# A change to a kernel

A Trainium2 kernel in raw Bass. Each change is traced through the code before it is run; then its result is given, and at the end why.

## The inputs

From the reference program:

~~~python
D_MODEL = 1024
BATCH = 1
SEQ = 256
DEPTH = 1
CHUNK = 128
N_SGU_GROUPS = 8
SGU_WIDTH = D_MODEL
SGU_GROUP_DIM = SGU_WIDTH // N_SGU_GROUPS
N_HEADS = 8
HEAD_DIM = 128
ATTN_WIDTH = N_HEADS * HEAD_DIM
Q_BLOCK = 128
D_FF = -(-8 * D_MODEL // (3 * 256)) * 256
EPS = 1e-6
_IN_SIZES = (SGU_WIDTH, SGU_WIDTH, ATTN_WIDTH, ATTN_WIDTH, ATTN_WIDTH, D_MODEL, D_MODEL, N_HEADS)
IN_WIDTH = sum(_IN_SIZES)
IN_SPLITS = tuple(int(s) for s in np.cumsum(_IN_SIZES)[:-1])
GRID_W = 64
N_MEM = 256
HEAD_DIM_2 = 64
MIX_WIDTH = D_MODEL
POOL_WIDTH = MIX_WIDTH // 4
POOL_WINDOWS = (2, 4, 8, 16)
POOL_GROUP = POOL_WIDTH // len(POOL_WINDOWS)
MLSTM_WIDTH = MIX_WIDTH // 4
MLSTM_HEADS = MLSTM_WIDTH // HEAD_DIM_2
MLSTM_CHUNK = 128
MLSTM_CONV = 5
ATTN_Q_WIDTH = MIX_WIDTH // 2
ATTN_Q_HEADS = ATTN_Q_WIDTH // HEAD_DIM_2
ATTN_KV_HEADS = ATTN_Q_HEADS // 4
ATTN_KV_WIDTH = ATTN_KV_HEADS * HEAD_DIM_2
ROPE_THETA = 10000.0
IN_COLS = sum(IN_SPLITS_2)
CA_HEADS = 4
N_EXPERTS = 16
def setup_inputs(seed=0):
    out = dict(first_inputs(seed))
    for name, value in second_inputs(seed + 1).items():
        if name != "x":
            out[name + "_2"] = value
    return out
def setup_inputs(seed=0):
    import zlib
    import numpy as np
    out = dict(_drawn_inputs(seed))
    spreads = {}
    factors = {'norm_mix_g_2': 2.904,
     'pool_scale_2': 4.181,
     'mlstm_norm_g_2': 6.765,
     'q_norm_g_2': 8.0,
     'k_norm_g_2': 8.0,
     'norm_mem_g_2': 8.0,
     'norm_ffn_g_2': 3.372}
    for name, (base, spread) in spreads.items():
        noise = np.random.default_rng([zlib.crc32(name.encode()), seed]).standard_normal(out[name].shape)
        drawn = base * np.exp(spread * noise) if base else spread * noise
        out[name] = jnp.asarray(drawn.astype(out[name].dtype))
    for name, factor in factors.items():
        out[name] = (out[name] * factor).astype(out[name].dtype)
    return out
~~~

## The kernel

This version passes the check below. Parts that the changes do not touch are left out, as marked.

~~~python
from contextlib import ExitStack
import concourse.bass as bass
from concourse import mybir
F32 = mybir.dt.float32
F32R = mybir.dt.float32r
U8 = mybir.dt.uint8
U32 = mybir.dt.uint32
ACT = mybir.ActivationFunctionType
ALU = mybir.AluOpType
AX = mybir.AxisListType
P = 128
T = 256
D = 1024
KD = 8
UNIT = 2048
NSPLIT = 4
NRAW = 3
NCON = 1072
EPS = 1e-6
NEG = -1e30
class Line:
    def __init__(self, sem):
        self.sem = sem
        self.ops = []
    def do(self, fn, after):
        self.ops.append((fn, [t for t in after if t is not None]))
        return self, len(self.ops) - 1
class Load:
    def __init__(self, sem, value):
        self.sem = sem
        self.value = value
def emit(lines, engines):
    wanted = set()
    for line in lines:
        for _, after in line.ops:
# ... lines 36 to 44 left out
    def program(line):
        def run(eng):
            seen = {}
            for i, (fn, after) in enumerate(line.ops):
                for t in after:
                    sem, value = (t.sem, t.value) if isinstance(t, Load) else (t[0].sem, counts[id(t[0]), t[1]])
                    if seen.get(id(sem), 0) < value:
                        eng.wait_ge(sem, value)
                        seen[id(sem)] = value
                ins = fn(eng)
                if (id(line), i) in wanted:
                    ins.then_inc(line.sem, 1)
        return run
    for line, register in zip(lines, engines):
        register(program(line))
def program(nc, io, out):
    ctx = ExitStack()
    with ctx:
        build(nc, ctx, io, out)
def build(nc, ctx, io, out):
    def place(name, shape, dt, at):
        with ExitStack() as below:
            if at:
                below.enter_context(nc.sbuf_tensor(name + "_at", [P, at], U8))
            return below.enter_context(nc.sbuf_tensor(name, shape, dt))
    def sem(name):
        return ctx.enter_context(nc.semaphore(name))
    pe, act_l, dve, pool, sp = lines = [Line(sem("s_" + n)) for n in ("pe", "act", "dve", "pool", "sp")]
    def mm(out_, lhsT, rhs, start, stop, *after):
        return pe.do(lambda e: e.matmul(out_, lhsT, rhs, start=start, stop=stop), after)
    def tr(out_, in_, *after):
        return pe.do(lambda e: e.transpose(out_, in_, ident[:, :]), after)
    def act(out_, in_, func, *after, **kw):
        return act_l.do(lambda e: e.activation(out_, in_, func, **kw), after)
    def tt(out_, a, b, op, *after, on=dve):
        return on.do(lambda e: e.tensor_tensor(out_, a, b, op), after)
    def ts(out_, a, s1, s2, op0, op1, *after, on=dve):
        if op1 is None:
            return on.do(lambda e: e.tensor_scalar(out_, a, s1, None, op0=op0), after)
        return on.do(lambda e: e.tensor_scalar(out_, a, s1, s2, op0=op0, op1=op1), after)
    def stt(out_, a, s, b, op0, op1, *after):
        return dve.do(lambda e: e.scalar_tensor_tensor(out=out_, in0=a, scalar=s, in1=b, op0=op0, op1=op1), after)
    def ttr(out_, a, b, scale, init, op0, op1, acc, *after):
        return dve.do(lambda e: e.tensor_tensor_reduce(out_, a, b, scale, init, op0, op1, acc), after)
    def copy(out_, a, *after, on=dve):
        return on.do(lambda e: e.tensor_copy(out_, a), after)
    def scan2(out_, a, b, op0, op1, *after):
        return dve.do(lambda e: e.tensor_tensor_scan(out_, a, b, 0.0, op0, op1), after)
    def reduce(out_, a, op, *after):
        return dve.do(lambda e: e.tensor_reduce(out_, a, AX.X, op), after)
    def scan(out_, a, op, *after):
        return dve.do(lambda e: e.tensor_tensor_scan(out_, a, a, 0.0, op, op), after)
    def power(out_, a, *after):
        n = a.shape[1]
        return pool.do(lambda e: e.tensor_tensor(out_, a, MH[:, 0:n], ALU.pow), [mh, *after])
    def fill(tile, value, *after):
        return pool.do(lambda e: e.memset(tile, value), after)
    def top8(value, place_, table, more, *after):
        m = dve.do(lambda e: e.max(value, table), after)
        i = dve.do(lambda e: e.max_index(place_, value, table), [m])
        return m, i, dve.do(lambda e: e.match_replace(table, value, table, -1.0), [i]) if more else None
    def recip(out_, a, *after):
        return dve.do(lambda e: e.reciprocal(out_, a), after)
    def load(line, dst, src, s, value, *after):
        line.do(lambda e: e.dma_start(dst, src).then_inc(s, 16), after)
        return Load(s, value)
    def at(kb):
        return int(kb * 1024)
    X = place("X", [P, 2, D], F32, 0)
    CON = place("CON", [P, NCON], F32, at(8))
    SM = place("SM", [P, 256], F32, at(13))
    SMALL = at(14)
    BF = place("BF", [P, 1], F32, SMALL)
    GBC = place("GBC", [P, 1], F32, SMALL + 16)
    SGC = place("SGC", [P, 8], F32, SMALL + 320)
    MH = place("MH", [P, 16], F32, SMALL + 352)
    XTH = place("XTH", [P, KD, T], F32R, at(15))
    XTL = place("XTL", [P, KD, T], F32R, at(23))
    RAW = [place(f"RAW{i}", [P, UNIT], F32, at(31 + 8 * i)) for i in range(NRAW)]
    SPH = [place(f"SPH{i}", [P, UNIT], F32R, at(55 + 16 * i)) for i in range(NSPLIT)]
    SPL = [place(f"SPL{i}", [P, UNIT], F32R, at(63 + 16 * i)) for i in range(NSPLIT)]
    XN = place("XN", [P, 2, D], F32, at(119))
    G = [place(f"G{i}", [P, D], F32, at(127 + 4 * i)) for i in range(2)]
    QT = place("QT", [P, 8, T], F32, at(135))
    KT = place("KT", [P, 8, T], F32, at(143))
    VA = place("VA", [P, 2, D], F32, at(151))
    MTH = place("MTH", [P, 8, T], F32R, at(143))
    MTL = place("MTL", [P, 8, T], F32R, at(151))
    TGB = place("TGB", [P, 8, T], F32, at(159))
    TGA = place("TGA", [P, 8, T], F32, at(167))
    WT = place("WT", [P, 8, P], F32, at(175))
    BSP = place("BSP", [P, 8, P], F32, at(179))
    AH = [place(f"AH{i}", [P, T], F32R, at(183 + i)) for i in range(2)]
    SN = [place(f"SN{i}", [P, 384], F32, at(186 + 1.5 * i)) for i in range(2)]
    PR = [place(f"PR{i}", [P, 384], F32, at(189 + 1.5 * i)) for i in range(2)]
    PT = [place(f"PT{i}", [P, 384], F32, at(192 + 1.5 * i)) for i in range(2)]
    TMP = [place(f"TMP{i}", [P, T], F32, at(195 + i)) for i in range(3)]
    GU = [place(f"GU{i}", [P, T], F32, at(197 + i)) for i in range(3)]
    HTH = place("HTH", [P, 8, T], F32R, at(143))
    HTL = place("HTL", [P, 8, T], F32R, at(151))
    MEMH = place("MEMH", [P, KD, T], F32R, at(159))
    MEML = place("MEML", [P, KD, T], F32R, at(167))
    FT = [place(f"FT{i}", [P, T], F32, at(175 + i)) for i in range(4)]
    MEM = place("MEM", [P, 2, D], F32, at(185))
    JUNK = place("JUNK", [P, D], F32, at(203))
    CK = place("CK", [P, 4, T], F32, at(199))
    CV = place("CV", [P, 2, 512], F32, at(203))
    RW = place("RW", [P, KD, 16], F32, at(12.25))
    AG = place("AG", [P, 2, 4, T], F32, at(119))
    QKG = place("QKG", [P, 640], F32, at(127))
    NG = place("NG", [P, T], F32, at(129.5))
    GS = at(130.5)
    CW = place("CW", [P, 4, 5], F32, GS)
    PSC = place("PSC", [P, 2], F32, GS + 80)
    UP = place("UP", [P, 2, T], F32, at(131))
    DT = place("DT", [P, 2, T], F32, at(133))
    CI = place("CI", [P, 4, 260], F32, at(135))
    CO = place("CO", [P, 4, T], F32, at(139.25))
    QK = place("QK", [P, 4, T], F32, at(143.25))
    MV = place("MV", [P, 2, 4, 65], F32, at(147.25))
    MO = place("MO", [P, 2, T], F32, at(149.5))
    AQK = place("AQK", [P, 2, 640], F32, at(151.5))
    AV = place("AV", [P, 2, P], F32, at(156.5))
    CTH = place("CTH", [P, 8, T], F32R, at(15))
    CTL = place("CTL", [P, 8, T], F32R, at(23))
    RT = place("RT", [P, 640], F32, at(175.5))
    QKT = place("QKT", [P, 5, T], F32, at(178))
    EX = [place(f"EX{i}", [P, 384], F32, at(183 + 1.5 * i)) for i in range(4)]
    GWR = place("GWR", [P, D], F32, at(179))
    GWH = place("GWH", [P, D], F32R, at(183))
    GWL = place("GWL", [P, D], F32R, at(187))
    HN = place("HN", [P, 4, 64], F32, at(189))
    HS = place("HS", [P, 2, T], F32, at(190))
    PWB = place("PWB", [P, 2, P], F32, at(192))
    LG = [place(f"LG{i}", [P, T], F32, at(131 + i)) for i in range(2)]
    MT2 = place("MT2", [P, T], F32, at(193))
    BC = place("BC", [P, T], F32, at(194))
    MS = place("MS", [P, T], F32, at(195))
    NAC = place("NAC", [P, 2, P], F32, at(196))
    SP_ = [place(f"SP{i}", [P, 512], F32, at(135 + 2 * i)) for i in range(4)]
    ST_ = [place(f"ST{i}", [P, 512], F32, at(119 + 2 * i)) for i in range(4)]
    CQ = place("CQ", [P, 4, T], F32, at(143))
    QR = place("QR", [P, 2, 512], F32, at(147))
    XQH = place("XQH", [P, KD, T], F32R, at(159))
    XQL = place("XQL", [P, KD, T], F32R, at(167))
    CP = place("CP", [P, 2, 4, T], F32, at(15))
    CPT = place("CPT", [P, 2, 4, T], F32, at(119))
    OTH = place("OTH", [P, 4, T], F32R, at(23))
    OTL = place("OTL", [P, 4, T], F32R, at(27))
    WFR = place("WFR", [P, D], F32, at(131))
    WFH = place("WFH", [P, D], F32R, at(159))
    WFL = place("WFL", [P, D], F32R, at(163))
    CL = place("CL", [P, T], F32R, at(198))
    CR = place("CR", [P, T], F32R, at(199))
    PIOTA = place("PIOTA", [P, 4], F32, SMALL + 416)
    HT = place("HT", [P, KD, T], F32, at(15))
    XS = place("XS", [P, KD, 512], F32, at(15))
    BD = place("BD", [16, 4, 16, 8], F32R, at(23))
    HH = place("HH", [P, 2, D], F32R, at(31))
    HL = place("HL", [P, 2, D], F32R, at(39))
    SEL = place("SEL", [P, 2, 512], F32R, at(47))
    IOTA = place("IOTA", [P, T], F32, at(51))
    AFT = place("AFT", [16, T], F32, at(52))
    IDXU = place("IDXU", [16, 32], U32, at(53))
    IDXF = place("IDXF", [16, 32], F32, at(53) + 128)
    GATE = place("GATE", [16, 32], F32, at(53) + 256)
    AFF = place("AFF", [P, 2, 16], F32, at(53) + 384)
    COLS = place("COLS", [P, 2, 16], F32, at(53) + 512)
    REP = place("REP", [16, 2, 4, 32], F32, at(53.75))
    SG = place("SG", [P, 512], F32, at(31))
    HHT = place("HHT", [P, 4, P], F32, at(33))
    YH = [place(f"YH{i}", [P, T], F32R, at(35 + i)) for i in range(2)]
    YL = [place(f"YL{i}", [P, T], F32R, at(37 + i)) for i in range(2)]
    GT = [place(f"GT{i}", [P, T], F32R, at(39 + i)) for i in range(2)]
    GF = place("GF", [P, D], F32, at(41))
    YG = place("YG", [P, 2, D], F32, at(15))
    SQ = place("SQ", [P, T], F32, at(23))
    RING = [place(f"RING{i}", [P, UNIT], F32, at(55 + 8 * i)) for i in range(19)]
    ONER = place("ONER", [16, P], F32R, at(14.5))
    PB = [ctx.enter_context(nc.psum_tensor(f"PB{i}", [P, 512], F32)) for i in range(8)]
    held = [[] for _ in range(8)]
    ident = CON[:, 0:128]
    MK = CON[:, 128:384]
    MKC = CON[:, 256:384]
    MKF = CON[:, 384:640]
    ROPE = CON[:, 640:896].rearrange("p (w t c) -> p w t c", w=2, t=2)
    ONE = CON[:, 896:1024]
    NEGI = CON[:, 1024:1064]
    HM = CON[:, 1064:1072]
    cols = iter(range(256))
    def small(n=1):
        c = [next(cols) for _ in range(n)]
        return SM[:, c[0]:c[0] + n]
# ... lines 238 to 242 left out
    def gain(i, name, *after):
        gains[i] += 16
        return load(act_l, G[i][:, :], io[name].rearrange("(a n) -> a n", a=1).to_broadcast([P, D]), s_g[i], gains[i], *after)
    def once(dst, src):
        load(act_l, dst, src, s_c, 0)
    def column(name):
        return io[name].rearrange("(n a) -> n a", a=1)
# ... lines 250 to 254 left out
    NU = io["wst"].shape[0]
# ... lines 256 to 260 left out
    def stream_load():
        u = state["loads"]
        if u < NU:
            state["loads"] += 1
            raw_in.append(load(sp, RAW[u % NRAW][:, :], io["wst"][u], s_w[u % NRAW], 16 * (u // NRAW + 1),
                               *raw_free.get(u - NRAW, ())))
# ... lines 267 to 276 left out
        src = RAW[u % NRAW][:, c]
# ... lines 278 to 287 left out
    def bg(n, on_pool=0):
        for i in range(n):
            if not split_piece(pool if i >= n - on_pool else dve):
                return
    def unit(u):
        while len(parts.get(u, ())) < 4:
            assert split_piece(), u
        return SPH[u % NSPLIT], SPL[u % NSPLIT], parts[u]
    def mm3(out_, lh, ll, rh, rl, first, last, *after):
        mm(out_, ll, rh, first, False, *after)
        mm(out_, lh, rl, False, False)
        return mm(out_, lh, rh, False, last)
    def wblock(u, s, bank, ah, al, ready, ahead=2, on_pool=0):
        hi, lo, got = unit(u)
        hv = hi[:, :].rearrange("p (k c) -> p k c", k=KD)
        lv = lo[:, :].rearrange("p (k c) -> p k c", k=KD)
        for k in range(KD):
            after = [got[k // 2], *ready] + (held[bank] if k == 0 else [])
            t = mm3(PB[bank][:, 0:T], hv[:, k, s * P:(s + 1) * P], lv[:, k, s * P:(s + 1) * P],
                    ah[:, k, :], al[:, k, :], k == 0, k == KD - 1, *after)
        if s == 1:
            unit_free[u] = t
        bg(ahead, on_pool)
        return t
    def rpart(u, nk, k0, c0, bank, ah, al, tile, first, last, ready, width=512):
        hi, lo, got = unit(u)
        cw = UNIT // nk
        hv = hi[:, :].rearrange("p (k c) -> p k c", k=nk)
        lv = lo[:, :].rearrange("p (k c) -> p k c", k=nk)
        for k in range(nk):
            x = slice(tile * P, (tile + 1) * P)
            after = [got[(k * cw + c0) // 512], *ready] + (held[bank] if first and k == 0 else [])
            t = mm3(PB[bank][:, 0:width], ah[:, k0 + k, x], al[:, k0 + k, x],
                    hv[:, k, c0:c0 + width], lv[:, k, c0:c0 + width], first and k == 0, last and k == nk - 1, *after)
        return t
    def rk(u, nk, k, xk, bank, ah, al, tile, first, last, *after):
        hi, lo, got = unit(u)
        cw = UNIT // nk
        c = slice(k * cw, k * cw + 512)
        x = slice(tile * P, (tile + 1) * P)
        return mm3(PB[bank][:, :], ah[:, xk, x], al[:, xk, x], hi[:, c], lo[:, c], first, last,
                   got[k * cw // 512], *(held[bank] if first else []), *after)
    def rchunk(u, banks, ah, al, ready):
        ts_ = []
        for t in range(2):
            for i in range(2):
                tok = rpart(u + i, 4, 4 * i, 0, banks[t], ah, al, t, i == 0, i == 1, ready[2 * t + i:2 * t + i + 1])
                if t == 1:
                    unit_free[u + i] = tok
                bg(2)
            ts_.append(tok)
        return ts_
    def rtile(uu, bank_, tile, ready, ahead=2, between=None, xh=XTH, xl=XTL):
        for i in range(2):
            tok = rpart(uu + i, 4, 4 * i, 0, bank_, xh, xl, tile, i == 0, i == 1, ready[i:i + 1])
            if tile == 1:
                unit_free[uu + i] = tok
            bg(ahead)
            if between and i == 0:
                between()
        return tok
    def rsqrt(ms, *after):
        r = small()
        return r, power(r, ms, *after)
    def prenorm(t, g, ready, free=()):
        m = [small(), small()]
        hs = [slice(512 * i, 512 * i + 512) for i in range(2)]
        a = [act(XN[:, t, hs[i]], X[:, t, hs[i]], ACT.Square, ready[i], *free, scale=1.0 / 32, accum_out=m[i]) for i in range(2)]
        d = stt(m[0], m[0], EPS, m[1], ALU.add, ALU.add, *a)
        r, p = rsqrt(m[0], d)
        return [stt(XN[:, t, hs[i]], X[:, t, hs[i]], r, G[g[0]][:, hs[i]], ALU.mult, ALU.mult, p, g[1], ready[i]) for i in range(2)]
    def turn(src, t, ready, banks):
        res = []
        for j in range(2):
            b = banks[j]
            for i in range(4):
                k = 4 * j + i
                w = tr(PB[b][:, i * P:(i + 1) * P], src[:, t, k * P:(k + 1) * P], ready[j], id_in, *held[b])
            res.append(w)
        return res
    def split_turned(t, turned, banks, hi, lo, free, between=None):
        res = []
        x = slice(t * P, (t + 1) * P)
        for j in range(2):
            ps = PB[banks[j]][:, :].rearrange("p (k c) -> p k c", k=4)
            h = act(hi[:, 4 * j:4 * j + 4, x], ps, ACT.Copy, turned[j], *free)
            l = tt(lo[:, 4 * j:4 * j + 4, x], ps, hi[:, 4 * j:4 * j + 4, x].bitcast(F32), ALU.subtract, h, *free)
            held[banks[j]] = [h, l]
            res.append(l)
            if between and j == 0:
                between()
        return res
    junk = [None, None]
    def postnorm(t, yb, g, ready):
        m = [small(), small()]
        hs = [slice(512 * i, 512 * i + 512) for i in range(2)]
        a, q = [], []
        for i in range(2):
            a.append(act(JUNK[:, hs[i]], PB[yb[i]][:, :], ACT.Square, *ready[i], junk[i], scale=1.0 / 32, accum_out=m[i]))
            junk[i] = a[i]
            q.append(tt(XN[:, t, hs[i]], PB[yb[i]][:, :], G[g[0]][:, hs[i]], ALU.mult, a[i], g[1]))
            held[yb[i]] = [q[i]]
        d = stt(m[0], m[0], EPS, m[1], ALU.add, ALU.add, *a)
        r, p = rsqrt(m[0], d)
        return [stt(X[:, t, hs[i]], XN[:, t, hs[i]], r, X[:, t, hs[i]], ALU.mult, ALU.add, p, q[i]) for i in range(2)]
# ... lines 393 to 396 left out
    n1 = prenorm(1, (0, g_mix), [x_in[1]] * 2)
# ... lines 398 to 413 left out
    def bank():
        nb[0] += 1
        return nb[0] % 4
    def forget_weights():
        for q in range(2):
            c = slice(512 * q, 512 * q + 512)
            h = act(WFH[:, c], WFR[:, c], ACT.Copy, con_in)
            l = tt(WFL[:, c], WFR[:, c], WFH[:, c].bitcast(F32), ALU.subtract, h)
        return l
# ... lines 423 to 441 left out
    def fox_factors(h):
        fox["ah", h] = ts(AH[h % 2][:, :], CL[:, :].bitcast(F32), HM[:, h:h + 1], None, ALU.mult, None, *lf, fox.get(("qk", h - 2)))
    def fox_scores(h):
# ... lines 445 to 447 left out
        S = PB[b]
# ... lines 449 to 464 left out
        n1 = ts(PR[i][:, P:384], PR[i][:, P:384], ri[:, 1:2], 0.5, ALU.mult, ALU.mult, r)
        fox["p", h] = (n0, n1)
    def fox_turn(h):
        i = h % 2
        for j in range(3):
            w = tr(PB[6][:, j * P:(j + 1) * P], PR[i][:, j * P:(j + 1) * P], *fox["p", h], *held[6])
        fox["tr", h] = w
        a = act(PT[i][:, :], PB[6][:, 0:384], ACT.Copy, w, fox.get(("pv", h - 2)))
        held[6] = [a]
        fox["pt", h] = a
    def fox_values(h):
        i = h % 2
        mm(PB[7][:, 0:T], VA[:, 0, h * P:(h + 1) * P], PT[i][:, 0:T], True, False, fox["pt", h], *v_ok[h], *held[7])
        w = mm(PB[7][:, P:T], VA[:, 1, h * P:(h + 1) * P], PT[i][:, T:384], False, True)
        fox["pv", h] = w
        c = copy(QT[:, h, :], PB[7][:, 0:T], w, fox["qk", h])
        held[7] = [c]
        yb_ok[h] = c
    def fox_slot(i, lo, hi):
        if lo <= i - 2 < hi:
            fox_values(i - 2)
        if lo <= i - 1 < hi:
            fox_turn(i - 1)
        if lo <= i < hi:
            fox_scores(i)
        if lo <= i < min(hi, 7):
            fox_factors(i + 1)
# ... lines 492 to 547 left out
        nmu, ms = small(), small()
# ... lines 549 to 557 left out
    def sgu(g):
        b = 4 + g % 2
        for c in range(2):
            w = mm(PB[b][:, c * P:(c + 1) * P], XN[:, c, g * P:(g + 1) * P], WT[:, g, :], True, True,
                   vn[c], keep, *(held[b] if c == 0 else []))
        m = stt(TMP[g % 2][:, :].rearrange("p (c t) -> p c t", c=2), PB[b][:, 0:T].rearrange("p (c t) -> p c t", c=2),
                SGC[:, g:g + 1], BSP[:, g, :].unsqueeze(1).to_broadcast([P, 2, P]), ALU.mult, ALU.add, w, con_in,
                mixed.get(g - 2))
        held[b] = [m]
        mixed[g] = stt(TGA[:, g, :], TGA[:, g, :], 1.0, TMP[g % 2][:, :], ALU.add, ALU.mult, tga[g], m)
    LAG = 2
# ... lines 569 to 578 left out
    def spatial(b):
        gu_free[b] = tt(TGA[:, b, :], GU[b % 3][:, :], TGA[:, b, :], ALU.mult, gu[b], mixed[b])
        mt[b] = stt(QT[:, b, :], TGA[:, b, :], 0.5, QT[:, b, :], ALU.mult, ALU.add, gu_free[b], yb_ok[b])
    def to_mixed(b):
        h = act(MTH[:, b, :], QT[:, b, :], ACT.Copy, mt[b], fox["pv", 7])
        mt[b] = tt(MTL[:, b, :], QT[:, b, :], MTH[:, b, :].bitcast(F32), ALU.subtract, h)
# ... lines 585 to 601 left out
    def w_out_tile(t, ah, al, ready, first_unit, done=None):
        res = []
        for n in range(2):
            for k in range(8):
                uu = first_unit + 2 * n + k // 4
                tok = rk(uu, 4, k % 4, k, 4 + 2 * t + n, ah, al, t, k == 0, k == 7, ready[k])
                if k % 4 == 3 and t == 1:
                    unit_free[uu] = tok
                if k % 4 == 3 and n == 0:
                    bg(4 if t else 2)
            res.append([tok])
        return res
# ... lines 614 to 625 left out
    n1 = prenorm(1, (0, g_ffn), x1)
# ... lines 627 to 655 left out
    def wblock_ffn(uu, s, b):
        return wblock(uu, s, b, XTH, XTL, xt)
    def ffn_down(f, uu, kk, tile, nf):
        hi, lo, got = unit(uu)
        x = slice(tile * P, (tile + 1) * P)
        for n in range(2):
            c = slice(kk * D + n * 512, kk * D + (n + 1) * 512)
            b = 4 + 2 * tile + n
            w = mm3(PB[b][:, :], HTH[:, f % 8, x], HTL[:, f % 8, x], hi[:, c], lo[:, c], f == 0, f == 21,
                    got[2 * kk + n], hid["lo", f], *(held[b] if f == 0 else []))
            nf.append(w)
        return w
    def gate_weights():
        for q in range(2):
            c = slice(512 * q, 512 * q + 512)
            h = act(GWH[:, c], GWR[:, c], ACT.Copy, gw_in)
            l = tt(GWL[:, c], GWR[:, c], GWH[:, c].bitcast(F32), ALU.subtract, h)
        return l
# ... lines 674 to 692 left out
    def last_downs(t, between=None):
        for i in range(3):
            if i == 2 and between:
                between()
            for kk in range(2):
                nf = []
                w = ffn_down(16 + 2 * i + kk, u + i, kk, t, nf)
            if t == 1:
                unit_free[u + i] = w
                if i == 0:
                    bg(4)
        return [[nf[0]], [nf[1]]]
# ... lines 705 to 712 left out
    s_c2 = sem("s_c2")
    def once2(dst, src, *after):
        load(act_l, dst, src, s_c2, 0, *after)
    def row(name, n):
        return io[name].rearrange("(a n) -> a n", a=1).to_broadcast([P, n])
# ... lines 718 to 723 left out
    n1 = prenorm(1, (0, g_nmix), x1)
# ... lines 725 to 761 left out
    def rotary(t, wq_, wb_, qb, bb):
        a0 = act(AQK[:, t, 0:512], PB[qb][:, :], ACT.Copy, wq_, ffn_done)
        held[qb] = [a0]
        a1 = act(AQK[:, t, 512:640], PB[bb][:, T:384], ACT.Copy, wb_)
        a2 = act(AV[:, t, :], PB[bb][:, 384:512], ACT.Copy, wb_)
        a3 = act(MO[:, t, :], PB[bb][:, 0:T], ACT.Tanh, wb_, scale=0.5)
        held[bb] = [a1, a2, a3]
        return [a0, a1], a2, a3
# ... lines 770 to 774 left out
        ms, r = small(heads), small(heads)
# ... lines 776 to 792 left out
    def turn_qk(t, x, banks):
        for c in range(5):
            bk = banks[c // 4]
            w = tr(PB[bk][:, (c % 4) * P:(c % 4 + 1) * P], AQK[:, t, c * P:(c + 1) * P], x, *held[bk])
        y = slice(t * P, (t + 1) * P)
        a = act(QKT[:, 0:4, y], PB[banks[0]][:, :].rearrange("p (c x) -> p c x", c=4), ACT.Copy, w, gw_read)
        a2 = act(QKT[:, 4, y], PB[banks[1]][:, 0:P], ACT.Copy, w)
        held[banks[0]] = [a]
        held[banks[1]] = [a2]
        qkt_ok.extend([a, a2])
# ... lines 803 to 816 left out
    def conv_product(b):
        bk = b % 2
        w = wblock(uc + b // 2, b % 2, bk, XTH, XTL, xt, 0)
        conv_in[b] = act(CI[:, b, 2:258], PB[bk][:, 0:T], ACT.Copy, w, edge)
        held[bk] = [conv_in[b]]
    def conv(bs):
        c = [ts(CO[:, b, :], CI[:, b, 0:T], CW[:, b, 0:1], None, ALU.mult, None, conv_in[b], c2_in, edge) for b in bs]
        for j in range(1, 5):
            c = [stt(CO[:, b, :], CI[:, b, j:j + T], CW[:, b, j:j + 1], CO[:, b, :], ALU.mult, ALU.add, ci)
                 for b, ci in zip(bs, c)]
        a = [act(QK[:, b, :], CO[:, b, :], ACT.Tanh, ci, ffn_done, scale=0.5) for b, ci in zip(bs, c)]
        for b, ai in zip(bs, a):
            qk_ok[b] = stt(QK[:, b, :], QK[:, b, :], 1.0, CO[:, b, :], ALU.add, ALU.mult, ai)
# ... lines 830 to 837 left out
    for t in range(2):
        w = tr(PB[7][:, t * P:(t + 1) * P], MT2[:, t * P:(t + 1) * P], mt, *held[7])
    pt = PB[7][:, 0:T].rearrange("p (t c) -> p t c", t=2)
    nac = copy(NAC[:, :, 0:64], pt[:, :, 0:64], w)
# ... lines 842 to 858 left out
    ct = {}
    def to_concat(k, src, ready):
        h = act(CTH[:, k, :], src, ACT.Copy, *ready, xt_read)
        l = tt(CTL[:, k, :], src, CTH[:, k, :].bitcast(F32), ALU.subtract, h, xt_read)
        ct[k] = l
        return [h, l]
    pb = (1, 0)
    def pool_means():
        for pr in range(2):
            for s in range(2):
                for g in (2 * pr, 2 * pr + 1):
                    w = mm(PB[pb[pr]][64 * (g % 2):64 * (g % 2) + 64, 0:T], UP[:, s, 64 * g:64 * g + 64], AG[:, s, g, :],
                           s == 0, s == 1, c2_in, *up_ok, *held[pb[pr]])
            held[pb[pr]] = [act(DT[:, pr, :], PB[pb[pr]][:, 0:T], ACT.Copy, w, *x1)]
        return w
    def pool_channels():
        for pr in range(2):
            ps, sc = PB[pb[pr]][:, T:512], PSC[:, pr:pr + 1]
            w = mm(ps, PWB[:, pr, :], DT[:, pr, :], True, True, *held[pb[pr]])
            h = act(CTH[:, pr, :], ps, ACT.Copy, w, xt_read, c2_in, scale=sc)
            ct[pr] = stt(CTL[:, pr, :], ps, sc, CTH[:, pr, :].bitcast(F32), ALU.mult, ALU.subtract, h)
            held[pb[pr]] = [ct[pr]]
        return w
    st = {}
    hs_ok = {}
    ex_free = {}
    def half(i):
        return slice(64 * (i % 2), 64 * (i % 2) + 64)
    def attn_scores(i):
# ... lines 888 to 893 left out
        for j in range(2):
            d = reduce(nm[:, 2 * j:2 * j + 2], PB[bs[j]][:, :].rearrange("p (t s) -> p t s", t=2), ALU.max, w)
        d = ts(nm, nm, -0.125, None, ALU.mult, None, d)
        e = []
        for j in range(2):
            pr = SP_[2 * (i % 2) + j]
            e += [act(pr[:, t * T:t * T + T], PB[bs[j]][:, t * T:t * T + T], ACT.Exp, d, st.get(("tr", i - 2)), qk_ok[3],
                      scale=0.125, bias=nm[:, 2 * j + t:2 * j + t + 1], accum_out=rs[:, 2 * j + t:2 * j + t + 1])
                  for t in range(2)]
        held[bs[0]] = held[bs[1]] = e
        st["e", i] = (e, rs)
    def attn_norm(i, on):
        e, rs = st["e", i]
        r = recip(rs, rs, *e)
        st["p", i] = [ts(SP_[2 * (i % 2) + j][:, t * T:t * T + T], SP_[2 * (i % 2) + j][:, t * T:t * T + T],
                         rs[:, 2 * j + t:2 * j + t + 1], None, ALU.mult, None, r, on=on) for j in range(2) for t in range(2)]
    def attn_turn(i):
        bs = (2 + 2 * (i % 2), 3 + 2 * (i % 2))
        st["pt", i] = []
        for j in range(2):
            pr = SP_[2 * (i % 2) + j]
            for t in range(2):
                for s in range(2):
                    w = tr(PB[bs[j]][:, s * T + t * P:s * T + t * P + P], pr[:, t * T + s * P:t * T + s * P + P],
                           *st["p", i], *held[bs[j]])
            a = act(ST_[2 * (i % 2) + j][:, :], PB[bs[j]][:, :], ACT.Copy, w, st.get(("pv", i - 2)), pool_done)
            held[bs[j]] = [a]
            st["pt", i].append(a)
        st["tr", i] = w
    def attn_values(i):
        for s in range(2):
            for j in range(2):
                w = mm(PB[6][half(j), 0:T], AV[:, s, half(j)], ST_[2 * (i % 2) + j][:, s * T:s * T + T], s == 0, s == 1,
                       *st["pt", i], *av_ok, *held[6])
        st["pv", i] = w
        held[6] = to_concat(2 + i, PB[6][:, 0:T], [w])
    def scan_scores(h):
        r = half(h)
        qb, kb = h // 2, 2 + h // 2
        S, NB = PB[7], PB[0]
# ... lines 934 to 939 left out
        for d in range(2):
# ... lines 941 to 944 left out
            if d == 0:
                e1 = stt(ex[:, 0:P], n[:, P:T], NAC[:, 1, g:g + 1], MKF[:, 0:P], ALU.add, ALU.add, nb_, nac, free, gw_read)
                e0 = stt(ex[:, P:384], n, NAC[:, 0, g:g + 1], MKF, ALU.add, ALU.add, nb_, nac, free)
            else:
                e1 = stt(ex[:, 0:T], n, NAC[:, 1, g:g + 1], MK, ALU.add, ALU.add, nb_, nac, free, gw_read)
                e0 = stt(ex[:, T:384], n[:, 0:P], NAC[:, 0, g:g + 1], MKC, ALU.add, ALU.add, nb_, nac, free)
            st["x", h, d] = act(ex[:, :], ex[:, :], ACT.Exp, e0, e1)
        held[0] = [e0]
    def scan_weights(h):
        S = PB[7]
        for d in range(2):
            ex = EX[(2 * h + d) % 4]
            sv = S[:, P:512] if d == 0 else S[:, 0:384]
            st["a", h, d] = stt(ex[:, :], ex[:, :], 1.0 / 32, sv, ALU.mult, ALU.mult, st["x", h, d], st["s", h])
        held[7] = [st["a", h, 1]]
    def scan_values(h):
        O = PB[1]
        fi, bi = (2 * h) % 4, (2 * h + 1) % 4
        f_, b_ = EX[fi], EX[bi]
        def o(c):
            return O[:, 65 * c:65 * c + 65]
# ... lines 966 to 982 left out
        held[1] = [x]
        hs_ok[h] = tt(HS[:, :, 64 * h:64 * h + 64], HN[:, 0:2, :], HN[:, 2:4, :], ALU.add, x, gw_read)
    cv_ok = []
    def ca_memory(q):
        c, t = divmod(q, 2)
        hi, lo, got = unit(uv + c)
        x = slice(t * P, (t + 1) * P)
        for k in range(KD):
            w = mm3(PB[6][:, 0:T], MEMH[:, k, x], MEML[:, k, x], hi[:, T * k:T * k + T], lo[:, T * k:T * k + T],
                    k == 0, k == KD - 1, got[k // 2], *memx, *held[6])
        if t == 1:
            unit_free[uv + c] = w
        cv_ok.append(act(CV[:, t, T * c:T * c + T], PB[6][:, 0:T], ACT.Copy, w, *x1))
        held[6] = cv_ok[-1:]
    for i in range(4):
# ... lines 998 to 1003 left out
        if i == 0:
            pool_done = pool_means()
        else:
            attn_turn(i - 1)
        attn_norm(i, pool if i < 3 else dve)
        scan_weights(i)
        ca_memory(i)
        if i >= 1:
            scan_values(i - 1)
        bg(4, 1)
    og = [stt(MO[:, t, :], MO[:, t, :], 1.0, NG[:, :], ALU.add, ALU.mult, mo_ok[t], c2_in) for t in range(2)][-1]
    def w_out2(t, n, ks):
        for k in ks:
            uu = u + 2 * n + k // 4
            tok = rk(uu, 4, k % 4, k, 2 + 4 * t + n, CTH, CTL, t, k == 0, k == 7, ct[k])
            if t == 1 and k % 4 == 3:
                unit_free[uu] = tok
        return [tok]
    w_out2(0, 0, range(3))
    attn_turn(3)
    scan_values(3)
    attn_values(2)
    w_out2(0, 0, (3,))
    w_out2(0, 1, range(4))
    attn_values(3)
    for n in range(2):
        w_out2(0, n, (4,))
    for n in range(2):
        w_out2(0, n, (5,))
    w_out2(1, 0, range(6))
    ms, r = small(8), small(8)
    a = act(CO[:, 0:2, :], HS[:, :, :], ACT.Square, *hs_ok.values(), *qk_ok.values())
    d = reduce(ms, CO[:, 0:2, :].rearrange("p t (h c) -> p (t h) c", c=64), ALU.add, a)
    d = ts(ms, ms, 4.0 / 64, 4 * EPS, ALU.mult, ALU.add, d)
    p = power(r, ms, d)
    hv = HS[:, :, :].rearrange("p t (h c) -> p (t h) c", c=64)
    x = tt(hv, hv, r.unsqueeze(2).to_broadcast([P, 8, 64]), ALU.mult, p, a)
    x = tt(HS[:, :, :], HS[:, :, :], MO[:, :, :], ALU.mult, x, og)
    def add_tile(t, ready, bank_=None):
        b = 4 + 2 * t if bank_ is None else bank_
        res = []
        for n in range(2):
            c = slice(n * 512, (n + 1) * 512)
            d = tt(X[:, t, c], X[:, t, c], PB[b + n][:, :], ALU.add, *ready[n])
            held[b + n] = [d]
            res.append(d)
        return res
    for b in range(2):
        for t in range(2):
            w = tr(PB[b][:, t * P:(t + 1) * P], HS[:, t, b * P:(b + 1) * P], x, *held[b])
        held[b] = to_concat(6 + b, PB[b][:, 0:T], [w])
    scan_end = w
    y0 = [w_out2(0, n, (6, 7)) for n in range(2)]
    x0 = add_tile(0, y0, 2)
    n0 = prenorm(0, (1, g_mem), x0, [pool_done])
    y1 = [w_out2(1, 0, (6, 7))]
    bg(4, 1)
    w_out2(1, 1, range(4))
    t0 = turn(XN, 0, n0, (0, 1))
    qx = [split_turned(0, t0, (0, 1), XQH, XQL, [])]
    bg(4, 1)
    y1.append(w_out2(1, 1, range(4, 8)))
    u += 4
    w_out2_done = y1[1][0]
    g_ffn2 = gain(0, "norm_ffn_g_2", og, x, c2_in)
    SC = P ** -0.5
    ca = {}
    QB, TB, SB = (4, 6), (5, 7), ((0, 1), (2, 3))
    def ca_query(t):
        w = rtile(u, QB[t], t, qx[t], 0, None, XQH, XQL)
        a = act(QR[:, t, :], PB[QB[t]][:, :], ACT.Copy, w, og, scan_end)
        held[QB[t]] = [a]
        ca["q", t] = a
        return w
    def ca_turn_query(t):
        for h in range(4):
            w = tr(PB[TB[t]][:, h * P:(h + 1) * P], QR[:, t, h * P:(h + 1) * P], ca["q", t], *held[TB[t]])
        a = act(CQ[:, :, t * P:(t + 1) * P], PB[TB[t]][:, :].rearrange("p (h c) -> p h c", h=4), ACT.Copy, w, w_out2_done)
        held[TB[t]] = [a]
        ca["qt", t] = a
    def ca_scores(t):
        bs = SB[t]
        nm, rs = small(4), small(4)
        e = []
        for j in range(2):
            for h in (2 * j, 2 * j + 1):
                w = mm(PB[bs[j]][:, (h % 2) * T:(h % 2) * T + T], CQ[:, h, t * P:(t + 1) * P], CK[:, h, :], True, True,
                       ca["qt", t], *held[bs[j]])
            d = reduce(nm[:, 2 * j:2 * j + 2], PB[bs[j]][:, :].rearrange("p (h s) -> p h s", h=2), ALU.max, w)
            d = ts(nm[:, 2 * j:2 * j + 2], nm[:, 2 * j:2 * j + 2], -SC, None, ALU.mult, None, d)
            ej = [act(CP[:, t, h, :], PB[bs[j]][:, (h % 2) * T:(h % 2) * T + T], ACT.Exp, d, w_out2_done,
                      scale=SC, bias=nm[:, h:h + 1], accum_out=rs[:, h:h + 1]) for h in (2 * j, 2 * j + 1)]
            held[bs[j]] = ej
            e += ej
        ca["scores", t] = w
        r = recip(rs, rs, *e)
        ca["p", t] = [ts(CP[:, t, h, :], CP[:, t, h, :], rs[:, h:h + 1], None, ALU.mult, None, r) for h in range(4)]
    def ca_turn(t):
        ca["pt", t] = []
        for j in range(2):
            b = SB[t][j]
            for h in (2 * j, 2 * j + 1):
                for s in range(2):
                    w = tr(PB[b][:, (h % 2) * T + s * P:(h % 2) * T + s * P + P], CP[:, t, h, s * P:(s + 1) * P], ca["p", t][h], *held[b])
            a = act(CPT[:, t, 2 * j:2 * j + 2, :], PB[b][:, :].rearrange("p (h c) -> p h c", h=2), ACT.Copy, w, *xturn[t])
            held[b] = [a]
            ca["pt", t].append(a)
        ca["turned", t] = w
    def ca_values(t):
        b = QB[t]
        for h in range(4):
            for s in range(2):
                w = mm(PB[b][:, h * P:(h + 1) * P], CV[:, s, P * h:P * h + P], CPT[:, t, h, s * P:(s + 1) * P], s == 0, s == 1,
                       ca["pt", t][h // 2], *cv_ok, *held[b])
        o = PB[b][:, :].rearrange("p (h c) -> p h c", h=4)
        x = slice(t * P, (t + 1) * P)
        h = act(OTH[:, :, x], o, ACT.Copy, w, w_out2_done)
        l = tt(OTL[:, :, x], o, OTH[:, :, x].bitcast(F32), ALU.subtract, h, w_out2_done)
        held[b] = [h, l]
        ca["o", t] = l
        ca["values", t] = w
    def ca_out(t, n):
        for k in range(4):
            tok = rk(u + 2 + n, 4, k, k, SB[t][n], OTH, OTL, t, k == 0, k == 3, ca["o", t])
        if t == 1:
            unit_free[u + 2 + n] = tok
        return [tok]
    x1 = add_tile(1, y1)
    n1 = prenorm(1, (1, g_mem), x1)
    ca_query(0)
    t1 = turn(XN, 1, n1, (2, 3))
    xturn = [t0, t1]
    qx.append(split_turned(1, t1, (2, 3), XQH, XQL, []))
# ... lines 1137 to 1139 left out
    bg(4, 1)
    ca_read = ca_query(1)
    ca_turn(0)
    ca_turn_query(1)
# ... lines 1144 to 1149 left out
    t0 = turn(XN, 0, n0, (4, 5))
    hts, hsplit = [], []
    split_done = [t for v in range(NU - 3, NU) for t in raw_free[v]]
    def token_copies(t, n, w, b):
        for j in range(2):
            src = PB[b[j]][:, :].rearrange("p (k c) -> p k c", k=4)
            dst = HT[:, 4 * j:4 * j + 4, t * P:(t + 1) * P]
            hts.append(act(dst, src, ACT.Copy, w[j], w_out2_done) if j else copy(dst, src, w[j], w_out2_done))
            held[b[j]] = [hts[-1]]
        h = act(HH[:, t, :], XN[:, t, :], ACT.Copy, *n, *split_done)
        hsplit.append(lambda: tt(HL[:, t, :], XN[:, t, :], HH[:, t, :].bitcast(F32), ALU.subtract, h, *split_done))
    def router_logits(t):
        for k in range(KD):
            w = mm(PB[4 + t][:, 0:16], HT[:, k, t * P:(t + 1) * P], RW[:, k, :], k == 0, k == KD - 1,
                   *hts[2 * t:2 * t + 2], con_in, *held[4 + t])
        return w
    def affinities(t, w):
        nmx, rs = small(), small()
        lg = PB[4 + t][:, 0:16]
        d = reduce(nmx, lg, ALU.max, w)
        d = ts(nmx, nmx, -1.0, None, ALU.mult, None, d)
        e = act(AFF[:, t, :], lg, ACT.Exp, d, *split_done, bias=nmx, accum_out=rs)
        held[4 + t] = [e]
        r = recip(rs, rs, e)
        return ts(AFF[:, t, :], AFF[:, t, :], rs, None, ALU.mult, None, r)
    o1 = [ca_out(1, n) for n in range(2)]
    u += 4
    token_copies(0, n0, t0, (4, 5))
    lg0 = router_logits(0)
    xs.append(add_tile(1, o1, 2))
    n1 = prenorm(1, (0, g_ffn2), xs[1])
    token_copies(1, n1, turn(XN, 1, n1, (6, 7)), (6, 7))
    lg1 = router_logits(1)
    af0 = affinities(0, lg0)
    hsplit[0] = hsplit[0]()
    af1 = affinities(1, lg1)
    hsplit[1] = hsplit[1]()
    NR = len(RING)
    q_end, s_end = [ca_read], [scan_end]
    ring_free = {8: [*hsplit], 9: n1, 10: [st["tr", 3]], 11: [ca["scores", 1]], 12: [st["pv", 3]], 13: q_end, 14: q_end,
                 15: s_end, 16: s_end, 17: s_end, 18: [ca["values", 1]]}
    halves = []
    for v in range(NU - 4, NU):
        i = 2 * (v % NSPLIT)
        ring_free[i] = ring_free[i + 1] = [unit_free[v]]
        halves.append([i, i + 1])
    order = [10, 12, 16, 17, 15, 13, 14, *halves[0], *halves[1], 11, 18, *halves[2], *halves[3], 9, 8]
    s_r = [sem(f"s_r{i}") for i in range(NR)]
    ring = {"n": 0}
    chunk_in, chunk_slot = [], []
    def ring_load(*after):
        n = ring["n"]
        if n >= 16 * 24:
            return
        ring["n"] += 1
        e, i = divmod(n, 24)
        src = io["wgu"][8 * e + i // 2, :, UNIT * (i % 2):UNIT * (i % 2) + UNIT] if i < 16 else io["wdn"][8 * e + i - 16]
        i = order[n % NR]
        chunk_slot.append(i)
        chunk_in.append(load(sp, RING[i][:, :], src, s_r[i], 16 * (n // NR + 1), *after))
    for n in range(NR):
        ring_load(*ring_free[order[n]])
    iota_in = load(act_l, IOTA[:, :], io["iota"], sem("s_iota"), 16, *split_done)
    for t, a in enumerate((af0, af1)):
        w = tr(PB[4][0:16, t * P:(t + 1) * P], AFF[:, t, :], a, *held[4])
    x = copy(AFT[:, :], PB[4][0:16, 0:T], w, *split_done)
    held[4] = [x]
    sel = []
    for q in range(4):
        s8 = slice(8 * q, 8 * q + 8)
        on, b = (dve, 6) if q == 3 else (pool, 5 + q)
        m, ix, x = top8(GATE[:, s8], IDXU[:, s8], AFT[:, :], q < 3, x, *split_done)
        xf = copy(IDXF[:, s8], IDXU[:, s8], ix, on=on)
        bd = tt(BD[:, q, :, :], IDXF[:, s8].unsqueeze(1).to_broadcast([16, 16, 8]),
                ident[0:16, 0:16].unsqueeze(2).to_broadcast([16, 16, 8]), ALU.mult, xf, w_out2_done, on=on)
        w = mm(PB[b][:, 0:P], ONER[:, :], BD[:, q, :, :].rearrange("p e c -> p (e c)"), True, True, bd, oner, *held[b])
        place_of = PB[b][:, 0:P].rearrange("p (e c) -> p e c", e=16)
        for t in range(2):
            dst = SEL[:, t, :].rearrange("p (e c) -> p e c", e=16)[:, :, s8]
            if q == 3:
                a = ts(dst, place_of, PIOTA[:, t:t + 1], None, ALU.is_equal, None, w, *split_done)
            else:
                a = act(dst, place_of, ACT.Abs, w, *split_done, bias=PIOTA[:, 2 + t:3 + t])
                a = act(dst, dst.bitcast(F32), ACT.Relu, a, scale=-1.0, bias=1.0)
            sel.append(a)
        held[b] = [a]
    rep = [copy(REP[:, j, :, :], src[:, :].unsqueeze(1).to_broadcast([16, 4, 32]), xf, m, *split_done, on=pool)
           for j, src in enumerate((IDXF, GATE))]
    xs_ok = []
    st = {"n": 0}
    def gather(k):
        b = 4 + k % 4
        c = slice(k * P, (k + 1) * P)
        for t in range(2):
            mm(PB[b][:, :], HL[:, t, c], SEL[:, t, :], t == 0, False, *sel, *hsplit, *held[b])
            w = mm(PB[b][:, :], HH[:, t, c], SEL[:, t, :], False, t == 1)
        if k == 0:
# ... lines 1247 to 1249 left out
            return w
        a = act(XS[:, k, :], PB[b][:, :], ACT.Copy, w) if k % 2 else copy(XS[:, k, :], PB[b][:, :], w)
        held[b] = [a]
        xs_ok.append(a)
        return w
    def expert_in(e, k):
        for b in range(2):
            n = st["n"]
            st["n"] += 1
            for c in range(4):
                w = mm(PB[b][32 * c:32 * c + 32, :], XS[:, k, 32 * e:32 * e + 32], RING[chunk_slot[n]][:, 512 * c:512 * c + 512],
                       k == 0, k == KD - 1, chunk_in[n], xs_ok[k], *([*held[b], *(st["others"] if e else [])] if k == 0 else []))
            ring_load(w)
        return w
    def expert_hidden(e, w):
# ... lines 1265 to 1268 left out
        for j in range(4):
            w = tr(PB[2][:, j * P:(j + 1) * P], SG[:, j * P:(j + 1) * P], m, *held[2])
        st["sg"] = w
        h = act(HHT[:, :, :].rearrange("p j c -> p (j c)"), PB[2][:, :], ACT.Copy, w, st.get("hht"), gathered)
# ... lines 1273 to 1276 left out
    def expert_out(e, m, h):
        b = 3 - m % 2
        for i in range(2):
            n = st["n"]
            st["n"] += 1
            for c in (2 * i, 2 * i + 1):
                for j in range(4):
                    w = mm(PB[b][32 * j:32 * j + 32, 0:T], HHT[:, j, 32 * c:32 * c + 32],
                           RING[chunk_slot[n]][:, T * (4 * (c % 2) + j):T * (4 * (c % 2) + j + 1)],
                           c == 0, c == 3, chunk_in[n], h, *(held[b] if c == 0 else []))
            ring_load(w)
        if m == 3:
            st["hht"] = w
# ... lines 1290 to 1294 left out
    def combine(e, m, y):
        g, c = GT[e % 2], slice(T * (m % 2), T * (m % 2) + T)
        res = []
        for t in range(2):
            own = e == 15 and m == 3
            b = t if own else 4 + 2 * t + m // 2
            x = slice(t * P, (t + 1) * P)
            mm(PB[b][:, c], g[:, x], YL[m % 2][:, :], own or (e == 0 and m % 2 == 0), False, *y, st["g"], *held[b])
            res.append(mm(PB[b][:, c], g[:, x], YH[m % 2][:, :], False, own or (e == 15 and m in (1, 2))))
        st["y", m % 2] = res[1]
        st["gt", e] = res[1]
        return res
    def row_columns():
        for j in range(2):
            w = mm(PB[3][:, 16 * j:16 * j + 16], REP[:, j, :, :].rearrange("p q c -> p (q c)"), ident[0:16, 0:16], True, True,
                   *rep, *held[3])
        a = copy(COLS[:, :, :], PB[3][:, 0:32].rearrange("p (j e) -> p j e", j=2), w)
        held[3] = [a]
        return a
# ... lines 1314 to 1319 left out
    cols_ok = row_columns()
    g_fin = load(act_l, GF[:, :], row("final_norm_g_2", D), sem("s_gf"), 16, gathered)
    for e in range(16):
        if e:
# ... lines 1324 to 1327 left out
        h = expert_hidden(e, w)
        for m in range(4 if e < 15 else 0):
            last = y if m else None
            y = expert_out(e, m, h)
            if m:
                combine(e, m - 1, last)
    s_out = sem("s_out")
    xs_read = w
    ms = [small(4), small(4)]
    sq = None
    yg = [[], []]
    parts_ = [[], []]
    def add_part(t, m, b, after):
        c = slice(T * m, T * m + T)
        a = tt(X[:, t, c], X[:, t, c], PB[b][:, T * (m % 2):T * (m % 2) + T], ALU.add, after)
        held[b] = [a]
        return a
    def add_square(t, m, b, after):
        nonlocal sq
        c = slice(T * m, T * m + T)
        a = add_part(t, m, b, after)
        sq = act(SQ[:, :], X[:, t, c], ACT.Square, a, sq, xs_read, scale=1.0 / 32, accum_out=ms[t][:, m:m + 1])
        parts_[t].append(sq)
        yg[t].append(tt(YG[:, t, c], X[:, t, c], GF[:, c], ALU.mult, a, g_fin, xs_read, on=pool if m < 3 else dve))
    for m in range(4):
        res = combine(15, m, expert_out(15, m, h))
# ... lines 1354 to 1362 left out
    for t in range(2):
        s = small()
        d = reduce(s, ms[t], ALU.add, *parts_[t])
        d = ts(s, s, EPS, None, ALU.add, None, d)
        r, p = rsqrt(s, d)
        o = [act(YG[:, t, 0:512], YG[:, t, 0:512], ACT.Copy, p, *yg[t], scale=r),
             ts(YG[:, t, 512:1024], YG[:, t, 512:1024], r, None, ALU.mult, None, p, *yg[t])]
        load(sp, out[t * P:(t + 1) * P, :], YG[:, t, :], s_out, 16 * t + 16, *o)
    sp.do(lambda e: e.nop(), [Load(s_out, 32)])
    block = ctx.enter_context(nc.Block())
    emit(lines, (block.tensor, block.scalar, block.vector, block.gpsimd, block.sync))
_OUTS = [((1, 256, 1024), 'float32')]
def lay_out(inputs):
    import numpy as np
    def tiles(w, k, c):
        return np.ascontiguousarray(w.reshape(k, P, c).transpose(1, 0, 2)).reshape(P, k * c)
    def w_chunk(w):
        return np.concatenate([tiles(w[:, 256 * i:256 * i + 256], 8, 256) for i in range(2)], axis=1)
    def r_chunk(w):
        return tiles(w, 8, 512)
    def rope_tables():
        pos = np.arange(T)
        f32 = np.float32
        inv = f32(10000.0) ** (-np.arange(16, dtype=f32) / f32(16))
        ang = np.concatenate([(pos // 64).astype(f32)[:, None] * inv, (pos % 64).astype(f32)[:, None] * inv], axis=1)
        c = np.repeat(np.cos(ang), 2, axis=1)
        s = np.repeat(np.sin(ang), 2, axis=1) * np.tile(np.array([-1, 1], f32), 32)
        both = np.stack([c, s]).astype(f32).reshape(2, 2, P, 64)
        return both.transpose(2, 0, 1, 3).reshape(P, 256)
    def pool_bands():
        s, t = np.arange(T)[:, None], np.arange(T)[None, :]
        out = []
        for win in (2, 4, 8, 16):
            lo, hi = np.clip(t - win // 2, 0, T), np.clip(t + win // 2, 0, T)
            out.append(((s >= lo) & (s < hi)) / (hi - lo) - (s == t))
        return np.stack(out, axis=1).astype(np.float32).reshape(2, P, 4, T).transpose(1, 0, 2, 3)
# ... lines 1399 to 1411 left out
    def gu_chunk(j):
        cols = [m[:, P * f:P * f + P] for f in (2 * j, 2 * j + 1) for m in (wg, wu)]
        return w_chunk(np.concatenate(cols, axis=1))
    def d_chunk(j):
        rows = wd[512 * j:512 * j + 512]
        return tiles(rows, len(rows) // P, 1024)
# ... lines 1418 to 1423 left out
    order = [h for b in range(4) for h in (b, 4 + b)]
# ... lines 1425 to 1445 left out
    def spread(w, places):
        out = np.zeros((w.shape[0], P), w.dtype)
        for c, where in enumerate(places):
            out[:, where] = w[:, c:c + 1]
        return out
# ... lines 1451 to 1453 left out
    return {
        "ag": pool_bands(),
        "qkg": np.concatenate([np.tile(a["q_norm_g_2"][0], 8), np.tile(a["k_norm_g_2"][0], 2)]),
# ... lines 1457 to 1466 left out
        "iota": np.tile(np.arange(T, dtype=np.float32), (P, 1)),
# ... lines 1468 to 1485 left out
def kernel(**inputs):
# ... lines 1487 to 1491 left out
    arrays, io = {}, {}
    for name, a in lay_out(inputs).items():
        a = _np.ascontiguousarray(a)
        arrays[f"in_{name}_dram"] = a
        io[name] = nc.dram_tensor(f"in_{name}_dram", a.shape, _mybir.dt.from_np(a.dtype), kind="ExternalInput").ap()
    out = nc.dram_tensor("out_0_dram", _OUTS[0][0], F32, kind="ExternalOutput").ap()
# ... lines 1498 to 1501 left out
~~~

## The check

Each version is built for the chip and then run in the instruction-level simulator with its race detector on. The run must end, and the outputs must be finite and agree with the reference within bounds. A version can fail by a data race, a semaphore race, a deadlock, NaN or inf, wrong values, a read of memory that it has not written, or a refusal by the build. The simulator fills memory that was never written with NaN and refuses most reads of bytes that still belong to an earlier tile.

## Change 1, to the kernel above

~~~diff
--- before.py
+++ after.py
@@ -1033,7 +1033,7 @@
     w_out2(1, 0, range(6))
     ms, r = small(8), small(8)
     a = act(CO[:, 0:2, :], HS[:, :, :], ACT.Square, *hs_ok.values(), *qk_ok.values())
-    d = reduce(ms, CO[:, 0:2, :].rearrange("p t (h c) -> p (t h) c", c=64), ALU.add, a)
+    co_read = d = reduce(ms, CO[:, 0:2, :].rearrange("p t (h c) -> p (t h) c", c=64), ALU.add, a)
     d = ts(ms, ms, 4.0 / 64, 4 * EPS, ALU.mult, ALU.add, d)
     p = power(r, ms, d)
     hv = HS[:, :, :].rearrange("p t (h c) -> p (t h) c", c=64)
@@ -1053,6 +1053,27 @@
             w = tr(PB[b][:, t * P:(t + 1) * P], HS[:, t, b * P:(b + 1) * P], x, *held[b])
         held[b] = to_concat(6 + b, PB[b][:, 0:T], [w])
     scan_end = w
+    NR = len(RING)
+    order = [10, 12, 16, 17, 15, 13, 14]
+    for v in range(NU - 4, NU):
+        i = 2 * (v % NSPLIT)
+        order += [i, i + 1] + ([11, 18] if v == NU - 3 else [])
+    order += [9, 8]
+    s_r = [sem(f"s_r{i}") for i in range(NR)]
+    ring = {"n": 0}
+    chunk_in, chunk_slot = [], []
+    def ring_load(*after):
+        n = ring["n"]
+        if n >= 16 * 24:
+            return
+        ring["n"] += 1
+        e, i = divmod(n, 24)
+        src = io["wgu"][8 * e + i // 2, :, UNIT * (i % 2):UNIT * (i % 2) + UNIT] if i < 16 else io["wdn"][8 * e + i - 16]
+        i = order[n % NR]
+        chunk_slot.append(i)
+        chunk_in.append(load(sp, RING[i][:, :], src, s_r[i], 16 * (n // NR + 1), *after))
+    for after in ((st["tr", 3], co_read), (st["pv", 3],), (scan_end,), (scan_end,), (scan_end,)):
+        ring_load(*after)
     y0 = [w_out2(0, n, (6, 7)) for n in range(2)]
     x0 = add_tile(0, y0, 2)
     n0 = prenorm(0, (1, g_mem), x0, [pool_done])
@@ -1184,31 +1205,12 @@
     hsplit[0] = hsplit[0]()
     af1 = affinities(1, lg1)
     hsplit[1] = hsplit[1]()
-    NR = len(RING)
-    q_end, s_end = [ca_read], [scan_end]
-    ring_free = {8: [*hsplit], 9: n1, 10: [st["tr", 3]], 11: [ca["scores", 1]], 12: [st["pv", 3]], 13: q_end, 14: q_end,
-                 15: s_end, 16: s_end, 17: s_end, 18: [ca["values", 1]]}
-    halves = []
+    ring_free = {8: [*hsplit], 9: n1, 11: [ca["scores", 1]], 13: [ca_read], 14: [ca_read], 18: [ca["values", 1]]}
     for v in range(NU - 4, NU):
         i = 2 * (v % NSPLIT)
         ring_free[i] = ring_free[i + 1] = [unit_free[v]]
-        halves.append([i, i + 1])
-    order = [10, 12, 16, 17, 15, 13, 14, *halves[0], *halves[1], 11, 18, *halves[2], *halves[3], 9, 8]
-    s_r = [sem(f"s_r{i}") for i in range(NR)]
-    ring = {"n": 0}
-    chunk_in, chunk_slot = [], []
-    def ring_load(*after):
-        n = ring["n"]
-        if n >= 16 * 24:
-            return
-        ring["n"] += 1
-        e, i = divmod(n, 24)
-        src = io["wgu"][8 * e + i // 2, :, UNIT * (i % 2):UNIT * (i % 2) + UNIT] if i < 16 else io["wdn"][8 * e + i - 16]
-        i = order[n % NR]
-        chunk_slot.append(i)
-        chunk_in.append(load(sp, RING[i][:, :], src, s_r[i], 16 * (n // NR + 1), *after))
-    for n in range(NR):
-        ring_load(*ring_free[order[n]])
+    while ring["n"] < NR:
+        ring_load(*ring_free[order[ring["n"]]])
     iota_in = load(act_l, IOTA[:, :], io["iota"], sem("s_iota"), 16, *split_done)
     for t, a in enumerate((af0, af1)):
         w = tr(PB[4][0:16, t * P:(t + 1) * P], AFF[:, t, :], a, *held[4])
~~~

### Trace

1. Diff in order.
   - Hunk 1 adds the name `co_read` for the DVE reduce that reads `CO[:, 0:2, :]`.
   - Hunk 2 moves `NR`, `order`, `s_r`, `ring`, `chunk_in`, `chunk_slot` and `ring_load` up to just after `scan_end = w`. It issues five ring loads there, with waits (`st["tr", 3]`, `co_read`), (`st["pv", 3]`,) and three times (`scan_end`,).
   - Hunk 3 deletes the old definitions, shrinks `ring_free`, and issues the other loads through `while ring["n"] < NR`.

2. Order of slots. The new `order` starts `[10, 12, 16, 17, 15, 13, 14]`. For v = NU-4 it adds a pair, for v = NU-3 a pair then 11, 18, then two more pairs, then 9, 8. The old list is the same: halves[0], halves[1], 11, 18, halves[2], halves[3], 9, 8. That is 7 + 8 + 2 + 2 = 19 = `NR`. The first five calls take n = 0..4, so slots 10, 12, 16, 17, 15. The later loop starts at n = 5, slot 13, and ends at n = 18, slot 8. Its lookups are 13, 14, the halves, 11, 18, 9 and 8, all keys of the new `ring_free`. Each semaphore value is `16 * (n // NR + 1)` = 16 on the first lap, with one semaphore per slot. The bookkeeping closes.

3. Names. `st` is still the attention dictionary at the early calls; it is rebound to `{"n": 0}` only after the top-8 part. `st["tr", 3]` comes from `attn_turn(3)` and `st["pv", 3]` from `attn_values(3)`, both earlier in the code. `co_read = d = reduce(...)` binds one token to both names. `scan_end` is bound on the line before.

4. Slot 10, bytes 135 to 143 KiB. `SP_` covers 135 to 143, and `CO` at 139.25 holds 4 KiB, to 143.25. `SP_` is last read by the transposes of `attn_turn(3)`, covered by `st["tr", 3]`. The Square scratch is written to `CO[:, 0:2, :]` (139.25 to 141.25) and read by the reduce, covered by `co_read`. Was the Square write finished? The reduce waits on `a`. `CI`, at 135 to about 139.06, is read by the convolution, whose results feed `qk_ok`, and the Square waits on `*qk_ok.values()`. Slot 10 closes with those two tokens.

5. Slot 12 starts at 55 + 8·12 = 151 KiB and ends at 159. Who lives there? `AQK` is at 151.5 to 156.5 and `AV` at 156.5 to 157.5. `AV` is last read by `attn_values(3)`, which `st["pv", 3]` covers. `MO` begins at 149.5 KiB = byte 153088 with shape [P, 2, 256] of 4 bytes, 2048 bytes, so it ends at byte 155136 = 151.5 KiB. The slot begins at byte 154624. The overlap is 512 bytes per partition, which is `MO[:, 1, 128:256]`.

6. When is that last read? By `x = tt(HS[:, :, :], HS[:, :, :], MO[:, :, :], ALU.mult, x, og)`, the second DVE multiply after the reduce. Between `co_read` and it stand `ts(ms, ms, ...)`, `power(r, ms, d)` on Pool, and `tt(hv, hv, ...)`, which waits on the power. Does the load of slot 12 wait on any of these? Its own tokens are `st["pv", 3]`, a PE matmul issued before the Square. The load before it on the SP queue adds `st["tr", 3]` and `co_read`. All of these can be met before `power` has even started. `scan_end`, which does follow `x` through the transposes of `HS`, is awaited only by the third load, after slot 12 has been issued. Nothing orders the DMA write of `RING[12]` after the DVE read of `MO`.

7. Could an earlier instruction on the SP queue hold it back? The stream loads ahead of it wait on `raw_free` tokens. The body of `split_piece` is partly left out, but tokens exist only for pieces traced earlier. Between the tt on `MO` and the new loads the code calls only `add_tile`'s definition, two transposes per bank and `to_concat`; no `bg` or `unit` runs there. So any stream load ahead of the five was traced before that multiply, and its wait names a piece traced before it as well. Such a token cannot imply that the multiply is done. In the old version the ring loads were traced much later, after `ca_out` and `prenorm` for the last layer, with the remaining stream loads ahead of them on SP; moving them up removes that distance and leaves slot 12 with only `st["pv", 3]`.

8. Does DMA latency order it? The Trainium skill's DMA page gives a fixed cost near 2 µs, but names the completion semaphore and a wait by the issuer as the ordering available. A fixed cost is not an order. The chain to be outrun also includes a cross-engine hop to Pool and a 512-element multiply, so the two accesses can come close or overlap in time.

9. Slots 16, 17 and 15, bytes 183 to 199 and 175 to 183. They hold `EX` (183 to 189), `HN`, `HS` (190 to 192), `PWB`, `MT2`, `BC`, `MS`, `NAC`, `CL`, then `RT` and `QKT`. `scan_end` is the last PE transpose of `HS`. It waits on `x`, which follows the scan results through `hs_ok`, and the PE pages give in-order completion of earlier matmuls, covering the reads of `QKT`, `PWB` and `EX`. Later buffers stay clear: `QR` ends at 151, `CQ` at 147, `CK` starts at 199. Some readers in `scan_scores` and `rotate` are left out, but no printed line contradicts this wait.

10. Deadlock? SP now stalls on `scan_end` before the later stream loads. `scan_end` needs `w_out2(1, 0, range(6))`, traced before it, with unit splits and their stream loads traced before the ring loads. No printed wait leads back to a later stream load. This question closes on trace order.

11. Weighing. The renaming, order and semaphores hold, and `co_read` repairs only slot 10's extra reader. Slot 12 still overwrites the last 512 bytes of `MO` with no wait on the multiply that reads them. If the DMA wins, wrong gate values would follow, but the unordered pair itself is met first by the race detector. The forecast is a data race between the load of `RING[12]` and the read of `MO[:, 1, 128:256]`.

Verdict before the run: it fails with a data race (chance of passing: 4 in 100).

### Result

The version failed with a data race.

~~~text
RaceCondition: Single-core race (core 0)
READ(MO) without proper synchronization with prior op WRITE(RING12) that updates s_r12 to 16, but this READ only waited on s_r12 >= 0. The prior op is SDMA packets on HWDGE queue of SP (qSPDynamicHW) engines 0,1,2,3,4,5,6,7,8,9,10,11,12,13,14,15 (#88 on engine 0).
Prior Instruction I-10664 :  SP DMACopy wait:S[s_pe]>=231 out=[dt.float32@RING12_set:[[2048, 128], [1, 2048]]] in=[dt.float32@in_wgu_dram_set+2048:[[4096, 128], [1, 2048]]] queue=qSPDynamicHW mode=Copy oob_is_err=True cce_op=AluOpType.bypass single_packet=False ant_dge_precooked=True  update:S[s_r12]+=16
Current Instruction I-9768 : DVE TensorTensor wait:S[s_dve]>=633 out=[dt.float32@HS_set:[[512, 128], [1, 512]]] in=[dt.float32@HS_set:[[512, 128], [1, 512]], dt.float32@MO_set:[[512, 128], [1, 512]]] op=AluOpType.mult  update:S[s_dve]++1
~~~

## Trying a fix

Steps 5 to 7 found this fault: I-10664 writes `RING12` after only `s_pe` >= 231, while I-9768, the DVE multiply, still reads `MO`. Adding `x`, that multiply's token, to slot 12's own wait supplies the missing order and keeps the early load.

~~~diff
--- before.py
+++ after.py
@@ -1073,5 +1073,5 @@
         chunk_slot.append(i)
         chunk_in.append(load(sp, RING[i][:, :], src, s_r[i], 16 * (n // NR + 1), *after))
-    for after in ((st["tr", 3], co_read), (st["pv", 3],), (scan_end,), (scan_end,), (scan_end,)):
+    for after in ((st["tr", 3], co_read), (st["pv", 3], x), (scan_end,), (scan_end,), (scan_end,)):
         ring_load(*after)
     y0 = [w_out2(0, n, (6, 7)) for n in range(2)]
~~~

At the early loads `x` still names the multiply by `MO`, so SP cannot issue slot 12 before that read ends. The next load already waits on `scan_end`, which follows `x`, so no wait cycle appears. No space or semaphore count changes. The other early slots keep tokens that cover every printed reader. What remains is a left-out reader in slots 15 to 17 that the first race hid, which seems unlikely. Chance of passing: 90 in 100.

The patched version passed the check.

The run confirms that slot 12's added wait on `x` closes the race with no deadlock; the patched version was not run on a chip. The patch cures the fault: it adds the one missing order and keeps all five early loads. It gives up only slot 12's freedom to be issued before the gating multiply. The forecast's "seems unlikely" is a guess at left-out readers, which this simulator run bears out.

## Why change 1 failed

The rule, from the code and the message, is that a load into reused SBUF must be ordered, by its own wait or an earlier one on its queue, after other engines' last use of the shared bytes of every buffer it overlaps, also of one that it meets only by its tail.

In the original kernel slot 12 had the same single token. Likely its late place on the SP queue, behind stream loads waiting for later split pieces, protected it; those lines are partly left out.

A chip could be harmed: the Trainium skill's architecture overview calls unsynchronized concurrent access to the same memory a real hazard, and no wait orders this pair. Wrong gate values on a chip: not run.

The trace in hindsight. Steps 5 and 6 decided it: the tail of `MO` inside slot 12, and the multiply that no token of that slot covers. Both hold. Step 7's account of the stream loads rests partly on the left-out body of `split_piece`. Step 9 rests on unseen readers in `scan_scores` and in left-out code that it calls `rotate`, a name that no printed line carries. The patched version's run shows, in the simulator, that the early slots 16, 17 and 15 behind `scan_end` bring no failure, and it bears out step 10's view that there is no deadlock. The trace named no second fault, and the run showed none.

To carry over. When a load into reused SBUF is issued earlier, list by byte range every buffer the slot overlaps, including one that overlaps only by its tail, and check that a wait orders the load after other engines' last use of each one. The wait may be the load's own or an earlier one on its queue, and a wait that earlier queue traffic used to supply may no longer stand ahead of the moved load.
